# A change to a kernel

A Trainium2 kernel in raw Bass. Each change is traced through the code before it is run; then its result is given, and at the end why.

## The inputs

From the reference program:

~~~python
D_MODEL = 2048
BATCH = 1
SEQ = 256
DEPTH = 1
DEC_BATCH = 8
DEC_SEQ = 1
PAST_LEN = 2048
PAGE_SIZE = 128
MIX_WIDTH = D_MODEL
GLA_WIDTH = MIX_WIDTH // 2
RWKV_WIDTH = MIX_WIDTH - GLA_WIDTH
GLA_HEADS = 4
GLA_DV = GLA_WIDTH // GLA_HEADS
GLA_DK = GLA_DV // 2
GLA_KEY_WIDTH = GLA_HEADS * GLA_DK
GLA_GATE_RANK = 16
GLA_GATE_NORMALIZER = 16.0
GLA_CHUNK = 64
RWKV_HEAD = 64
RWKV_HEADS = RWKV_WIDTH // RWKV_HEAD
RWKV_W_RANK = 64
RWKV_A_RANK = 64
RWKV_G_RANK = 128
GLA_SPLITS = (GLA_KEY_WIDTH, GLA_KEY_WIDTH, GLA_WIDTH, GLA_GATE_RANK, GLA_WIDTH)
RWKV_SPLITS = (RWKV_WIDTH, RWKV_W_RANK, RWKV_WIDTH, RWKV_WIDTH, RWKV_A_RANK, RWKV_G_RANK)
GLA_COLS = sum(GLA_SPLITS)
RWKV_COLS = sum(RWKV_SPLITS)
IN_COLS = GLA_COLS + RWKV_COLS
N_GROUPS = 4
EXPERTS_PER_GROUP = 8
TOP_K_IN_GROUP = 2
EXPERT_FF = 512
NORM_EPS = 1e-6
GLA_NORM_EPS = 1e-5
RWKV_GN_EPS = 64e-5
kernel_name = 'hymba_gla_rwkv7_hmoe_adaln'
~~~

The reference program's inputs, by name, type and shape:

~~~text
x_prompt: float32 [1, 256, 2048]
x_sample: float32 [8, 1, 2048]
state_gla: float32 [1, 8, 4, 128, 256]
state_rwkv: float32 [1, 8, 16, 64, 64]
state_shift: float32 [1, 8, 3328]
c_prompt: float32 [1, 2048]
c_sample: float32 [8, 2048]
w_ada: float32 [1, 2048, 12288]
b_ada: float32 [1, 12288]
norm_mix: float32 [1, 2048]
norm_ffn: float32 [1, 2048]
w_in: float32 [1, 2048, 6416]
gla_gate_w2: float32 [1, 16, 512]
gla_gate_b: float32 [1, 512]
gla_norm: float32 [1, 256]
rwkv_mu: float32 [1, 3328]
rwkv_w0: float32 [1, 1024]
rwkv_w2: float32 [1, 64, 1024]
rwkv_a0: float32 [1, 1024]
rwkv_a2: float32 [1, 64, 1024]
rwkv_g2: float32 [1, 128, 1024]
rwkv_k_k: float32 [1, 1024]
rwkv_k_a: float32 [1, 1024]
rwkv_r_k: float32 [1, 16, 64]
rwkv_gn_w: float32 [1, 1024]
rwkv_gn_b: float32 [1, 1024]
w_out: float32 [1, 2048, 2048]
w_router_group: float32 [1, 2048, 4]
w_router_expert: float32 [1, 2048, 32]
w_exp_gate: float32 [1, 4, 8, 2048, 512]
w_exp_up: float32 [1, 4, 8, 2048, 512]
w_exp_down: float32 [1, 4, 8, 512, 2048]
norm_final: float32 [2048]
w_ada_final: float32 [2048, 4096]
b_ada_final: float32 [4096]
~~~

## The kernel

This version passes the check below. Parts that the changes do not touch are left out, as marked.

~~~python
from contextlib import ExitStack
import numpy as np
import concourse.bass as bass
from concourse import mybir
F32 = mybir.dt.float32
F32R = mybir.dt.float32r
I32 = mybir.dt.int32
ALU = mybir.AluOpType
ACT = mybir.ActivationFunctionType
AX = mybir.AxisListType
P = 128
D = 2048
KD = D // P
NP_ = 256
NS = 8
NT = NP_ + NS
TC = NP_ // P
COND = 1 + NS
CPAD = 32
BANK = 512
# ... lines 21 to 29 left out
NEXP = NG * NE
# ... lines 31 to 36 left out
NPAIRS = NEXP // 2
EPS, GLA_EPS, GN_EPS = 1e-6, 1e-5, 64e-5
# ... lines 39 to 44 left out
M_SH1, M_SC1, M_GT1, M_SH2, M_SC2, M_GT2, M_SHF, M_SCF = range(8)
def hymba_layer(nc, x_prompt, x_sample, state_gla, state_rwkv, state_shift, c_prompt, c_sample,
# ... lines 47 to 50 left out
                y_prompt, y_sample, sg_prompt, sr_prompt, ss_prompt, sg_sample, sr_sample, ss_sample, scratch):
    ctx = ExitStack()
    with ctx:
        sems = {}
        def S(name):
            if name not in sems:
                sems[name] = ctx.enter_context(nc.semaphore(name))
            return sems[name]
# ... lines 59 to 73 stand in the diff
                if name in steps.split():
                    return S(sem), steps.split().index(name) + 1
            raise KeyError(name)
        def sb(name, cols, rows=P, dt=F32):
            return ctx.enter_context(nc.sbuf_tensor(name, [rows, cols], dt))
        sizes = (("ring", (MOE_SLOTS - 1) * RING + KD * NT), ("ht", KD * NT), ("g2", 1024), ("pj", NTILE * NT))
        with ExitStack() as parts:
            ring_r, ht_r, g2_r, pj_r = (parts.enter_context(nc.sbuf_tensor(f"{name}_parts", [P, cols], F32R))
                                  for name, cols in sizes)
        ring, ht_flat, g2, pj_flat = (sb(name, cols) for name, cols in sizes)
        ta = ring[:, MIX_SLOTS * RING:MOE_SLOTS * RING]
        tb = ring[:, 2 * RING:MIX_SLOTS * RING]
        xt_flat = sb("xt", KD * NT)
        xt = xt_flat[:].rearrange("p (k n) -> p k n", n=NT)
        ht = ht_flat[:].rearrange("p (k n) -> p k n", n=NT)
        pj = pj_flat[:].rearrange("p (k n) -> p k n", n=NT)
        mod = sb("mod", 8 * KD * COND)[:].rearrange("p (s k n) -> p s k n", s=8, n=COND)
        vecs = sb("vecs", V_END)
        ident = sb("ident", P)
        ones = sb("ones", P)
# ... lines 94 to 100 left out
        misc = sb("misc", 1040)
# ... lines 102 to 106 left out
        gscale = sb("gscale", KD * COND)[:].rearrange("p (k n) -> p k n", n=COND)
# ... lines 108 to 110 left out
        pb = [ctx.enter_context(nc.psum_tensor(f"pb{i}", [P, BANK], F32)) for i in range(8)]
# ... lines 112 to 180 left out
        SI = 8
# ... lines 182 to 197 left out
        h_tok = room(TC * D).rearrange("p (c k r) -> p c k r", c=TC, r=P)
        xg = room(KD * P).rearrange("p (k s) -> p k s", s=P)
# ... lines 200 to 205 left out
        y_hi, y_lo = (pj_r[:, at[0] + i * D:at[0] + (i + 1) * D] for i in range(2))
        hs_tok = xg.rearrange("p k s -> p (k s)")[0:NS].rearrange("p (k r) -> p k r", r=P)
# ... lines 208 to 211 left out
        assert at[0] + 2 * D <= NTILE * NT
        pwt = g2_r[:, 0:NT]
        h2s = misc[:, 0:KD * NS].rearrange("p (k n) -> p k n", n=NS)
        slot_no = misc[:, 128:256].rearrange("p (a s) -> p a s", a=2)
        own_slot = misc[0:NS, 256:384]
        own_w = comb[:, TC, :]
        eight = misc[:, 384:392]
        acc_s = misc[:, 392:520].rearrange("p (k n) -> p k n", n=NS)
# ... lines 220 to 229 stand in the diff
        def slot(s):
            if s >= MOE_SLOTS:
                return (side_y, side_h)[s - MOE_SLOTS]
            return ring[:, s * RING:(s + 1) * RING]
        def weight_tile(mem, s, m):
            return mem[:, s * RING:(s + 1) * RING].rearrange("p (k c) -> p k c", c=256)[:, :, m * P:(m + 1) * P]
        def ada_src(sec):
            return (w_ada[0, :, sec * D:(sec + 1) * D] if sec < 6 else
                    w_ada_final[:, (sec - 6) * D:(sec - 5) * D]).rearrange("(k p) c -> p k c", p=P)
        x_again = pj_flat[:, TK7 * NT:TK7 * NT + TC * D].rearrange("p (c d) -> p c d", d=D)
        x_kept = mod[:, M_SCF, :, 1:COND]
# ... lines 241 to 251 left out
        def early_slot(j):
            return pj_flat[:, EARLY_AT[j % 3]:EARLY_AT[j % 3] + D]
# ... lines 254 to 267 left out
        def levels(flat, size):
            v = flat.rearrange("p (b n) -> p b n", n=size)
            return v, v[:, :, size // 2 - 1:size // 2].to_broadcast([P, GLA_H * NP_ // size, size])
        GA, XG = 4 * NPAIRS + 2, 2 * NPAIRS + 1
# ... lines 272 to 278 left out
        SH_BANKS = (1, 6, 7, 0)
# ... lines 280 to 286 left out
        EARLY_PER_TILE = (0, 1, 2, 1, 2, 1, 2, 1, 2, 2, 2, 1, 2, 2, 1, 2, 2, 1, 2, 2, 1)
        GROUPS = [slice(c * CH, (c + 1) * CH) for c in range(NCH)] + [slice(NP_, NT)]
        def gn_step(n, i):
            last = NCH - 1
# ... lines 291 to 304 stand in the diff
        R2_SLOTS = (1, 2, 0)
        OUT_SLOTS = (0, 1, 2, 3)
        LEVELS = 8
        @block.sync
        def _(sp):
            def ada_load(sec):
                src = ada_src(sec)
                for i in range(8):
# ... lines 313 to 315 left out
                    sp.dma_start(slot(s).rearrange("p (k c) -> p k c", c=D), src[:, 2 * i:2 * i + 2, :])\
                        .then_inc(S(f"ring_full{s}"), 16)
            sp.dma_start(c_row[0:1, :], c_prompt).then_inc(S("c_in"), 16)
            sp.dma_start(c_row[1:COND, :], c_sample).then_inc(S("c_in"), 16)
# ... lines 320 to 377 left out
            def out_load(i):
# ... lines 379 to 381 left out
                elif s == 3:
                    sp.wait_ge(S("rs_out"), 16 * RD // SI)
                    sp.wait_ge(S("ys_row"), RD // SI)
                    sp.wait_ge(*once("sr_ps"))
# ... lines 386 to 392 left out
            sp.wait_ge(*once("sr_ps"))
            sp.wait_ge(S("ck_s"), 2 * NCH)
            def expert_load(pair, step, s, q):
# ... lines 396 to 401 left out
                sp.dma_start(slot(s).rearrange("p (k f) -> p k f", f=src.shape[2]), src).then_inc(S(f"m_full{s}"), 16)
# ... lines 403 to 427 left out
            with sp.Fori(2, NPAIRS) as i:
                for step in range(STEPS):
                    expert_loads(i, step, i * STEPS + (step - 2))
            sp.wait_ge(*once("cap_ready"))
            count = sp.value_load(most[0:1, 0:1], min_val=0, max_val=NP_)
            with sp.If(count > CAP):
                with sp.Fori(1, PASSES) as ps:
                    with sp.Fori(0, NPAIRS) as i:
                        for step in range(STEPS):
                            expert_loads(i, step, ps * (NPAIRS * STEPS) + i * STEPS + (step - 2))
            for b in (0, 1, 2, 3, 4, 5, 6, 7):
                if b in END_DVE:
                    sp.wait_ge(S("yo_d"), END_DVE.index(b) + 1)
                else:
                    sp.wait_ge(S("yo_p"), END_ACT.index(b) + 1)
                cols = slice((b // 2) * BANK, (b // 2 + 1) * BANK)
# ... lines 444 to 450 stand in the diff
            link = Chain(pool, "consts")
            link(pool.memset(ident[:], 0.0))
            link(pool.memset(bones[:], 0.0))
            link(pool.memset(ones[:], 1.0))
# ... lines 455 to 458 left out
            link(pool.affine_select(out=ident[:], in_=ident[:], compare_op=ALU.not_equal, fill=1.0, base=0,
                                    pattern=[[-1, P]], channel_multiplier=1))
            link(pool.affine_select(out=mstrict[:], in_=ones[:], compare_op=ALU.is_gt, fill=0.0, base=0,
                                    pattern=[[1, P]], channel_multiplier=-1))
            for h in range(2):
                r = slice(RD * h, RD * h + RD)
# ... lines 465 to 472 left out
            pool.dma_start(gl_w, w_in[0, :, D:D + GATE_RANK].rearrange("(k p) c -> p k c", p=P)).then_inc(S("shift_in"), 16)
# ... lines 474 to 513 left out
            pool.tensor_copy(gla_to.rearrange("p (h d) -> p h d", d=P),
                             ident[0:GLA_H, 0:GLA_H].unsqueeze(2).to_broadcast([GLA_H, GLA_H, P])).then_inc(S("consts"), 1)
# ... lines 516 to 519 left out
            for first, last in ((0, 7), (7, 14), (14, 16)):
                at = (pj_flat[:, TWA * NT:TWA * NT + 252], pj_flat[:, TGL * NT:TGL * NT + 252], rstd[:, 0:72])[first // 7]
                at = at.rearrange("p (k c) -> p k c", c=NG + NEXP)
                rows = slice(first * P, last * P)
# ... lines 524 to 548 left out
            for n in range(RD // SI):
                rows = slice(n * SI, (n + 1) * SI)
# ... lines 551 to 563 left out
                pool.dma_start(state_out[:, rows, :], s_).then_inc(S("rs_out"), 16)
                rs_link(pool.tensor_tensor(rt, s_, over_i(vr), ALU.mult))
                sum_keys(rt)
                pool.tensor_copy(y_row[:, rows].unsqueeze(2), rt[:, :, 0:1]).then_inc(S("ys_row"), 1)
# ... lines 568 to 594 left out
            rlink(pool.tensor_copy(own_slot.rearrange("p (a s) -> p a s", a=2)[:, :, 0:NS], ident[0:NS, 0:NS].unsqueeze(1).to_broadcast([NS, 2, NS])))
            for k in range(KD):
# ... lines 597 to 601 left out
                pool.tensor_tensor(u_mid[k % 2][:, NP_:NT], xt[:, k, NP_:NT], gscale[:, k, 1:COND], ALU.mult)\
                    .then_inc(S("um_pool"), 1)
                if k < KD - 1:
                    pool.wait_ge(S("sq_mid"), k + 1)
                    if k == 0:
                        pool.tensor_copy(sq_acc, sq_mid[0]).then_inc(S("sq_acc"), 1)
                    else:
# ... lines 609 to 618 stand in the diff
                pool.tensor_tensor(dst, dst, row, ALU.add).then_inc(S("yo_p"), 1)
        @block.scalar
        def _(act):
            act.wait_ge(S("c_in"), 32)
# ... lines 623 to 625 left out
            rows = [[b_ada[0], b_ada_final],
# ... lines 627 to 632 left out
            for g, group in enumerate(rows):
# ... lines 634 to 650 left out
            def root(n):
                act.wait_ge(S("ms_sum"), n)
                act.activation(rstd, rstd, ACT.Sqrt).then_inc(S("rms_root"), 1)
            def ada(sec):
# ... lines 655 to 659 left out
                act.copy(early_row if sec in (2, 3) else ada_row[:], pb[7][:]).then_inc(S("ada_evac"), 1)
            for k in range(KD):
                act.wait_ge(S("xT_ps"), k + 1)
                act.copy(xt[:, k, :], pb[2 + k % 4][:, 0:NT]).then_inc(S("xT_evac"), 1)
# ... lines 664 to 669 left out
            def upper(q):
                for k in range(4 * q, 4 * q + 4):
                    act.activation(ht[:, k, 0:NP_], ht[:, k, 0:NP_], ACT.Identity, bias=mod[:, M_SH1, k, 0:1],
                                   scale=gscale[:, k, 0:1]).then_inc(S("h_act"), 1)
            def hi(q):
                act.copy(ht_hi[:, 4 * q:4 * q + 4, :], ht[:, 4 * q:4 * q + 4, :]).then_inc(S("h_hi"), 1)
            def weight_hi(t):
# ... lines 677 to 680 left out
                act.copy(w_hi[:, t % 2], weight_tile(ring, in_slot(t), t % 2)).then_inc(S("w_hi"), 1)
            def evac(t):
                act.wait_ge(S("in_ps"), t + 1)
                src, d = pb[t % 2][:, 0:NT], IN_DEST[t]
                if t >= GLA_TILES:
                    act.activation(pj[:, d, :], src, ACT.Identity, scale=om_mu[:, d - TR:d - TR + 1])
                    act.copy(so_raw[:, d - TR, :], src[:, NP_ - 1:NT]).then_inc(S("ev_a"), 1)
# ... lines 688 to 695 left out
            def level_exp(l):
                act.wait_ge(S("lv_d"), l + 1)
                link(act.activation(e_flat, e_flat, ACT.Abs))
                act.activation(e_flat, e_flat, ACT.Exp, scale=-1.0).then_inc(S("lv_e"), 1)
# ... lines 700 to 712 left out
            act.copy(gl_hi, gl_w).then_inc(once("gl_hi")[0], 1)
# ... lines 714 to 746 left out
            def v_out(i):
                act.wait_ge(S("vt_ps"), i + 1)
                act.copy(v_tok[:, i // 2, (i % 2) * BANK:(i % 2 + 1) * BANK], pb[6][:]).then_inc(S("vt_evac"), 1)
# ... lines 750 to 776 left out
            act.copy(k_row, pb[2][0:NS, :]).then_inc(once("ks_evac")[0], 1)
# ... lines 778 to 809 left out
            def rate_out(first, n):
                for i in range(first, first + n):
                    t = i % 8
                    act.wait_ge(S("rs_ps"), i + 1)
                    dst, at = ((t0, V_W0), (rb, V_A0))[i // 8]
# ... lines 815 to 845 left out
            act.activation(gla_row, gla_row, ACT.Sqrt).then_inc(once("gla_root")[0], 1)
# ... lines 847 to 849 left out
            act.activation(kn, pb[7][0:RH, 0:NT], ACT.Sqrt).then_inc(once("kn_root")[0], 1)
# ... lines 851 to 863 left out
            act.activation(sv[:, :, 1, :], t0[:, :, NP_:NT], ACT.Exp, scale=-HALF_E).then_inc(once("sv_w")[0], 1)
# ... lines 865 to 868 left out
            act.copy(ht[:, 0:8, :], o_gla).then_inc(once("gla_moved")[0], 1)
            act.wait_ge(S("ev_a"), GLA_TILES // 2 + 26)
            for b in range(7):
                act.wait_ge(S("so_ps"), b + 1)
                n = min(BANK, RCOLS - b * BANK)
                act.copy(shift_out[:, b * BANK:b * BANK + n], pb[b % 2][0:COND, 0:n]).then_inc(S("so_evac"), 1)
# ... lines 875 to 883 left out
            def out_hi(ks):
                act.copy(ht_hi[:, ks, :], ht[:, ks, :]).then_inc(S("o_hi"), 1)
# ... lines 886 to 889 left out
            def gn_sqrt(n):
                g = GROUPS[n]
                act.wait_ge(S("gn_dve"), gn_step(n, 1))
                act.activation(rb[:, :, g], rb[:, :, g], ACT.Sqrt).then_inc(S("gn_act"), 1)
# ... lines 894 to 897 left out
            for c in range(NCH):
                def inverse_out(l):
                    for hf in range(2):
                        js = slice(4 * hf, 4 * hf + 4)
                        act.wait_ge(S("iv_p"), c * 10 + (2 * l - 1 + hf))
                        act.copy(pm[:, js, :], eight(P_BANKS[hf])[:, 0:4, :]).then_inc(S("iv_pe"), 1)
                def turned_out(i, dst, bank):
                    act.wait_ge(S("ck_v"), c * 3 + (i + 1))
                    act.copy(dst, eight(bank)).then_inc(S("ck_ve"), 1)
# ... lines 907 to 914 left out
                if c == 0:
                    act.wait_ge(*once("sh_rows_ps"))
                    act.copy(sh_turned, pb[6][:]).then_inc(once("sh_rows_ev")[0], 1)
                act.wait_ge(S("ck_u"), c + 1)
                act.copy(um, eight(3)).then_inc(S("ck_ue"), 1)
# ... lines 920 to 926 left out
                for hf in range(2):
                    act.wait_ge(S("ck_sa"), c * 2 + (hf + 1))
                    act.copy(sa[:, 4 * hf:4 * hf + 4, :], eight(P_BANKS[hf])[:, 0:4, :]).then_inc(S("ck_sae"), 1)
                act.wait_ge(S("ck_y"), c * 2 + 2)
                act.copy(y8[:, :, c * CH:(c + 1) * CH], eight(3)).then_inc(S("ck_yev"), 1)
            act.wait_ge(*once("sr_ps"))
            act.copy(sr_new, eight(0)).then_inc(once("sr_evac")[0], 1)
            def out_weight_hi(t):
# ... lines 935 to 938 left out
                act.copy(w_hi[:, m], weight_tile(ring, s, m)).then_inc(S("w_hi"), 1)
            def x_out(k):
                act.wait_ge(S("xT_ps"), KD + k + 1)
                act.copy(xt[:, k, 0:NP_], pb[X_BANKS[k % 2]][:, 0:NP_]).then_inc(S("xT_evac"), 1)
# ... lines 943 to 955 left out
            def mid_parts(k):
# ... lines 957 to 960 left out
                act.activation(sq_mid[k % 2], xt[:, k, :], ACT.Square).then_inc(S("sq_mid"), 1)
# ... lines 962 to 981 left out
            act.activation(ms_all, ms_all, ACT.Sqrt).then_inc(once("ms_root")[0], 1)
            act.wait_ge(*once("lg_ps"))
            act.copy(lg_t, pb[6][0:NG + NEXP, 0:NT]).then_inc(once("lg_evac")[0], 1)
            mid_out(KD - 1)
            def tokens_out(c):
                act.wait_ge(*once("rs_mid"))
                act.wait_ge(S("h2t_evac"), KD)
                act.activation(h_tok[:, c], h_tok[:, c], ACT.Identity, scale=ms_tok[:, c:c + 1]).then_inc(S("h_norm"), 1)
            tokens_out(0)
            act.wait_ge(*once("rt_d1"))
            act.activation(g_exp, g_exp, ACT.Exp).then_inc(once("rt_e1")[0], 1)
            act.wait_ge(*once("rt_d2"))
            act.activation(e2, e2, ACT.Exp).then_inc(once("rt_e2")[0], 1)
            tokens_out(1)
            def sh_out(b):
                act.wait_ge(S("sh_ps"), b + 1)
# ... lines 998 to 1004 stand in the diff
                    k = 4 * b + j
                    last = act.activation(own(xg[:, k:k + 1, :]),
                                          own(pb[GATHER_BANKS[b]][:, j * P:(j + 1) * P].rearrange("p (k s) -> p k s", s=P)),
                                          ACT.Identity, bias=shx[:, k, 0:1])
                last.then_inc(S("m_xga"), 1)
            def moe_act(ps):
                moe_gather_out(ps * GA, 0)
                if isinstance(ps, int):
                    act.wait_ge(*once("cap_ready"))
                    counts["act"] = act.value_load(most[0:1, 0:1], min_val=0, max_val=NP_)
                def pair(i, shift=False):
                    t = ps * NPAIRS + i
# ... lines 1017 to 1019 left out
                    act.wait_ge(S("m_wt"), t + 1)
                    act.copy(pwt[:, 0:NP_], pb[7][:, 0:NP_]).then_inc(S("m_wte"), 1)
                    moe_gather_out(ps * GA + i * 4 + 4, 0)
                    act.wait_ge(S("m_hp"), t + 1)
                    act.copy(hid_t, pb[6][:].rearrange("p (c s) -> p c s", s=P)).then_inc(S("m_ht"), 1)
                    if shift:
                        for b in range(8):
                            sh_out(b)
                    for n in range(4):
                        if n < 3:
                            act.wait_ge(S("m_yb"), t * 3 + n + 1)
                        else:
                            act.wait_ge(S("m_step"), t * STEPS + 6)
                        act.copy(y_hi[:, n * BANK:(n + 1) * BANK], pb[2 + n][:]).then_inc(S("m_yh"), 1)
# ... lines 1034 to 1038 left out
                with act.Fori(SH_PAIR + 1 if isinstance(ps, int) else 0, NPAIRS) as i:
# ... lines 1040 to 1042 left out
            with act.If(count > CAP):
                with act.Fori(1, PASSES) as ps:
                    moe_act(ps)
            act.activation(root_in, root_in, ACT.Sqrt)
# ... lines 1047 to 1059 stand in the diff
                dst, _, c = y_end(b)
                rows = dst.shape[0]
                act.activation(dst, pb[END_BANKS[b % 6]][0:rows, :], ACT.Identity, scale=ms_tok[0:rows, c:c + 1])\
                    .then_inc(S("yo_a"), 1)
        @block.vector
        def _(dve):
# ... lines 1066 to 1069 left out
            dve.tensor_copy(ct[:, :, 0:COND], pb[0][:, 0:KD * COND].rearrange("p (k n) -> p k n", n=COND))\
# ... lines 1071 to 1087 left out
            def rms_start(n):
                dve.wait_ge(S("ms_ps"), n)
                dve.tensor_scalar(rstd, pb[0][:, 0:NT], 1.0 / D, EPS, ALU.mult, ALU.add).then_inc(S("ms_sum"), 1)
# ... lines 1091 to 1103 left out
            def ada(sec):
# ... lines 1105 to 1107 left out
                dst = mod[:, bass.ds(sec, 1)].rearrange("p o (g j) r -> p (o g) j r", g=4)
# ... lines 1109 to 1165 left out
            dve.tensor_copy(x_kept, xt[:, :, NP_:NT]).then_inc(once("x_kept")[0], 1)
# ... lines 1167 to 1321 left out
            dve.reciprocal(gla_row, gla_row).then_inc(once("gla_inv")[0], 1)
# ... lines 1323 to 1337 left out
            dve.reciprocal(kn, kn).then_inc(once("kn_inv")[0], 1)
# ... lines 1339 to 1420 left out
            for c in range(NCH):
# ... lines 1422 to 1443 left out
                if c == 1:
                    dve.tensor_copy(xt[:, :, NP_:NT], x_kept).then_inc(once("x_back")[0], 1)
# ... lines 1446 to 1450 left out
                for l in range(1, 6):
# ... lines 1452 to 1455 left out
                    if l == 5 and c == 0:
                        dve.wait_ge(*once("shx_ps"))
                        dve.tensor_copy(shx, pb[6][:, 0:KD * COND].rearrange("p (k n) -> p k n", n=COND))
                        dve.tensor_copy(shw_e, pb[6][0:NG + NEXP, 256:256 + COND]).then_inc(once("shx_ready")[0], 1)
# ... lines 1460 to 1485 left out
                for hf in range(2):
# ... lines 1487 to 1492 left out
                    dve.tensor_tensor(st[:, js, :], st[:, js, :],
                                      wc[:, js, c:c + 1].to_broadcast([P, 4, CH]), ALU.mult).then_inc(S("ck_s"), 1)
            dve.wait_ge(*once("ys_ps"))
# ... lines 1496 to 1525 left out
            for t in range(KD):
# ... lines 1527 to 1533 left out
                dve.tensor_tensor(xt[:, t, NP_:NT], xt[:, t, NP_:NT], tmp_s, ALU.add).then_inc(S("x1"), 1)
                if t + 2 < KD:
                    out_weight_lo(t + 2)
            for c, bank in enumerate(MS_BANKS):
                m = P if c != TC else NS
                dve.wait_ge(S("ms_ps"), 2 + c)
                dst = ms_tok[0:m, c:c + 1] if c <= TC else rs_own
# ... lines 1541 to 1543 left out
            dve.reciprocal(ms_all, ms_all).then_inc(once("rs_mid")[0], 1)
            dve.wait_ge(*once("rs_mid"))
            dve.wait_ge(*once("lgt_ps"))
# ... lines 1547 to 1560 left out
            dve.tensor_tensor(g_exp, lg[:, :, 0:NG], top_g.unsqueeze(2).to_broadcast([P, 3, NG]), ALU.subtract)\
                .then_inc(once("rt_d1")[0], 1)
# ... lines 1563 to 1569 left out
            dve.tensor_tensor(e2, top_2, top_1, ALU.subtract).then_inc(once("rt_d2")[0], 1)
            dve.wait_ge(*once("rt_e1"))
            link(dve.tensor_reduce(w_1, g_exp, axis=AX.X, op=ALU.add))
            dve.wait_ge(*once("rt_e2"))
# ... lines 1574 to 1582 left out
            dve.tensor_tensor(wide, oh_1.unsqueeze(2).to_broadcast([P, 3, NG, NE]), by_g, ALU.mult).then_inc(once("routed")[0], 1)
            dve.wait_ge(*once("routed"))
            dve.wait_ge(*once("hsx_ps"))
# ... lines 1586 to 1590 left out
            dve.wait_ge(*once("rk_ps"))
            sl = slots[:, :, 0:NEXP]
            link(dve.tensor_reduce(most_f, pb[1][:, 2 * NEXP:3 * NEXP], axis=AX.X, op=ALU.max))
            dve.tensor_copy(most[:, 0:1], most_f).then_inc(once("cap_ready")[0], 1)
# ... lines 1595 to 1604 left out
            def moe_gather_out(ga, b):
                dve.wait_ge(S("m_ga"), ga + (b + 1))
                dve.tensor_tensor(own(xg[:, 4 * b:4 * b + 4, :]), own(pb[GATHER_BANKS[b]][:].rearrange("p (k s) -> p k s", s=P)),
                                  shx[:, 4 * b:4 * b + 4, 0:1].unsqueeze(3).to_broadcast([P, 4, 2, CAP]), ALU.add)\
                    .then_inc(S("m_xgd"), 1)
            def moe_add(t):
                for k in range(KD):
# ... lines 1612 to 1614 left out
                    dve.scalar_tensor_tensor(out=xt[:, k, 0:NP_], in0=out[:, 0:NP_], scalar=mod[:, M_GT2, k, 0:1],
                                             in1=xt[:, k, 0:NP_], op0=ALU.mult, op1=ALU.add).then_inc(S("m_add"), 1)
            def moe_dve(ps):
                if not isinstance(ps, int):
                    dve.tensor_scalar(sl, sl, -float(CAP), None, ALU.add)
                    dve.memset(own_w, 0.0).then_inc(S("m_next"), 1)
                    dve.wait_ge(S("m_next"), ps)
# ... lines 1622 to 1627 stand in the diff
                if isinstance(ps, int):
                    counts["dve"] = dve.value_load(most[0:1, 0:1], min_val=0, max_val=NP_)
                def pair(i):
                    t = ps * NPAIRS + i
# ... lines 1632 to 1635 left out
                    for q in range(2):
                        r = slice(SLOT * q, SLOT * q + SLOT)
# ... lines 1638 to 1646 left out
                    for n in range(4):
                        dve.wait_ge(S("m_yh"), t * 4 + n + 1)
                        cols = slice(n * BANK, (n + 1) * BANK)
                        dve.tensor_tensor(y_lo[:, cols], pb[2 + n][:], y_hi[:, cols].bitcast(F32), ALU.subtract)\
                            .then_inc(S("m_yl"), 1)
                if isinstance(ps, int):
                    pair(0)
                with dve.Fori(1 if isinstance(ps, int) else 0, NPAIRS) as i:
# ... lines 1655 to 1659 left out
                    moe_dve(ps)
            for k in range(KD):
                dve.wait_ge(S("m_last"), k + 1)
                out = pb[LAST_BANKS[k % 3]]
# ... lines 1664 to 1688 stand in the diff
            pe.wait_ge(S("consts"), N_CONSTS)
            pe.wait_ge(*once("c_silu"))
            for k in range(KD):
                last = pe.transpose(pb[0][:, k * COND:(k + 1) * COND], c_row[:, k * P:(k + 1) * P], ident[0:COND, 0:COND])
            last.then_inc(once("cT_ps")[0], 1)
            def sum_squares(n):
                pe.wait_ge(S("norm_sq"), n + 3)
                for k in range(KD):
                    last = pe.matmul(pb[0][:, 0:NT], ones[:], ht[:, k, :], start=(k == 0), stop=(k == KD - 1))
                last.then_inc(S("ms_ps"), 1)
            def ada_piece(sec, i):
# ... lines 1700 to 1708 left out
                w = slot(s).rearrange("p (k c) -> p k c", c=D)
# ... lines 1710 to 1733 left out
            def x_turn(q):
                for k in range(4 * q, 4 * q + 4):
# ... lines 1736 to 1740 left out
                    pe.transpose(bank[:, NP_:NT], x_row[:, k * P:(k + 1) * P], ident[0:NS, 0:NS]).then_inc(S("xT_ps"), 1)
# ... lines 1742 to 2074 left out
            def shift_logits():
# ... lines 2076 to 2078 left out
                pe.matmul(pb[6][0:NS, 36:72], shw_e[:, 1:COND], some, start=True, stop=True).then_inc(once("shw_ps")[0], 1)
# ... lines 2080 to 2225 left out
            last.then_inc(once("sr_ps")[0], 1)
            pe.wait_ge(S("ys_row"), RD // SI)
            pe.transpose(pb[5][0:RD, 0:P], y_row, ident[:]).then_inc(once("ys_ps")[0], 1)
# ... lines 2229 to 2262 left out
            def mid_turn(k):
# ... lines 2264 to 2267 left out
                pe.transpose(pb[7][0:NS, NP_:NP_ + P], u_mid[k % 2][:, NP_:NT], ident[:]).then_inc(S("h2t_ps"), 1)
# ... lines 2269 to 2298 left out
            mid_logits(KD - 1).then_inc(once("lg_ps")[0], 1)
            mid_turn(KD - 1)
            pe.wait_ge(*once("lg_evac"))
            for c in range(3):
                rows = P if c < TC else NS
                last = pe.transpose(pb[2][0:rows, c * 36:(c + 1) * 36], lg_t[:, c * P:c * P + rows], ident[0:36, 0:36])
            last.then_inc(once("lgt_ps")[0], 1)
# ... lines 2306 to 2318 stand in the diff
            pe.wait_ge(S("h2t_evac"), KD)
            for k in range(KD):
                last = pe.transpose(pb[0][:, 128 + k * NS:128 + (k + 1) * NS], hs_tok[:, k, :], ident[0:NS, 0:NS])
            last.then_inc(once("hsx_ps")[0], 1)
            pe.wait_ge(*once("routed"))
            m = [wide[:, c].rearrange("p g e -> p (g e)") for c in range(TC)]
            pe.matmul(pb[1][:, 0:NEXP], mstrict[:], m[0], start=True, stop=True)
            pe.matmul(pb[1][:, NEXP:2 * NEXP], ones[:], m[0], start=True, stop=False)
            pe.matmul(pb[1][:, NEXP:2 * NEXP], mstrict[:], m[1], start=False, stop=True)
            pe.matmul(pb[1][:, 2 * NEXP:3 * NEXP], ones[:], m[0], start=True, stop=False)
            pe.matmul(pb[1][:, 2 * NEXP:3 * NEXP], ones[:], m[1], start=False, stop=True).then_inc(once("rk_ps")[0], 1)
            pe.wait_ge(*once("cap_ready"))
            def moe_gather(b):
                bank = pb[GATHER_BANKS[b]]
                for j in range(4):
                    for c in range(TC):
                        last = pe.matmul(bank[:, j * P:(j + 1) * P], h_tok[:, c, 4 * b + j, :], disp[:, c, :],
# ... lines 2336 to 2373 left out
            def moe_pe(ps):
                pe.wait_ge(S("m_dp"), ps * 17 + 1)
                if not isinstance(ps, int):
                    pe.wait_ge(S("m_hid"), ps * NPAIRS)
# ... lines 2378 to 2385 left out
                def pair(i, first=False, shift=False):
# ... lines 2387 to 2392 left out
                    if not first:
                        pe.wait_ge(S("m_yl"), t * 4)
# ... lines 2395 to 2406 left out
                    for c in range(TC):
                        last = pe.transpose(pb[7][:, c * P:(c + 1) * P], disp[:, c, :], ident[:])
# ... lines 2409 to 2414 left out
                    for c in range(4):
                        last = pe.transpose(pb[6][:, c * P:(c + 1) * P], sg_in_rows[:, c, :], ident[:])
# ... lines 2417 to 2421 left out
                    moe_step(t, 4)
                    if shift:
                        pe.wait_ge(S("m_xga"), xg_out + 3)
# ... lines 2425 to 2433 stand in the diff
                    with pe.Fori(1, SH_PAIR) as i:
                        pair(i)
                    pair(SH_PAIR, shift=True)
                with pe.Fori(SH_PAIR + 1 if isinstance(ps, int) else 0, NPAIRS) as i:
# ... lines 2438 to 2440 left out
            with pe.If(count > CAP):
                with pe.Fori(1, PASSES) as ps:
                    moe_pe(ps)
                pe.wait_ge(S("m_yl"), PASSES * NPAIRS * 4)
            def last_scatter(k):
                pe.wait_ge(S("m_yl"), (NPAIRS - 1) * 4 + k // 4 + 1)
                if k >= 3:
                    pe.wait_ge(S("m_done"), k - 2)
# ... lines 2449 to 2494 stand in the diff
N_MASKS = 8
N_STATE = 160
_OUTS = [("y_prompt", (1, NP_, D)), ("y_sample", (NS, 1, D)), ("sg_prompt", (1, 1, GLA_H, GLA_DK, GLA_DV)),
         ("sr_prompt", (1, 1, RH, RD, RD)), ("ss_prompt", (1, 1, RCOLS)), ("sg_sample", (1, NS, GLA_H, GLA_DK, GLA_DV)),
         ("sr_sample", (1, NS, RH, RD, RD)), ("ss_sample", (1, NS, RCOLS))]
def kernel(**inputs):
# ... lines 2501 to 2504 left out
    for name, value in inputs.items():
        a = np.ascontiguousarray(value)
        arrays[f"in_{name}"] = a
        args[name] = nc.dram_tensor(f"in_{name}", a.shape, mybir.dt.from_np(a.dtype), kind="ExternalInput").ap()
    for name, shape in _OUTS:
        args[name] = nc.dram_tensor(f"out_{name}", shape, F32, kind="ExternalOutput").ap()
# ... lines 2511 to 2514 left out
~~~

## The check

Each version is built for the chip and then run in the instruction-level simulator with its race detector on. The run must end, and the outputs must be finite and agree with the reference within bounds. A version can fail by a data race, a semaphore race, a deadlock, NaN or inf, wrong values, a read of memory that it has not written, or a refusal by the build. The simulator fills memory that was never written with NaN and refuses most reads of bytes that still belong to an earlier tile.

## Change 1, to the kernel above

~~~diff
--- before.py
+++ after.py
@@ -59,15 +59,15 @@
         ONCE = {
             "pe_step": (
                 "cT_ps vec_ps shs_ps gl_ps gz_ps vs_ps kd_ps ks_ps gst_ps os_ps gn_ps kn_ps sv_ps sh_rows_ps shx_ps shw_ps "
-                "sr_ps ys_ps lg_ps lgt_ps hsx_ps rk_ps rs_ps_end "),
+                "sr_ps ys_ps lg_ps lgt_ps hsx_ps rk_ps rs_ps_end rss_ps "),
             "act_step": (
                 "c_silu gl_hi g_ln eg kd_e vs_evac kd_evac ks_evac gst_evac gates_act "
                 "gos_evac gla_sq kk_sq gla_root kn_root rate sv_w gla_moved sv_rest sv_evac sh_rows_ev sr_evac ms_root "
-                "lg_evac rt_e1 rt_e2 sq_s rs_root "),
+                "lg_evac rt_e1 rt_e2 sq_s rs_root rss_root "),
             "dve_step": (
                 "c_zeroed cT_ready vecs_ready h_low gl_lo shs_ready x_kept gl_ready g_z g_log kd kk_raw gla_ms "
                 "gla_inv gla_done kn_inv cw ka kk_done ck_zero shx_ready shw_ready x_back y_all ms_ready rs_mid "
-                "rt_d1 rt_d2 routed cap_ready x2_s u_s rs_sum rs_tok "),
+                "rt_d1 rt_d2 routed cap_ready shs_in_ready x2_s u_s sqs_ready sqs_wide rs_sum rss_sum rs_tok rss_tok "),
         }
         def once(name):
             for sem, steps in ONCE.items():
@@ -220,10 +220,15 @@
         ms_tok = misc[:, 520:523]
         root_in = misc[:, 523:524]
         ms_all, rs_own = misc[:, 520:532], misc[:, 524:532]
-        sh_rows, shs_rows = ht_flat[:, 0:D], ht_flat[0:NS, D:2 * D]
+        sh_rows, shs_rows = ht_flat[:, 0:D], ht_flat[:, D:D + P]
+        shs_in = misc[:, 532:532 + P]
         sq_end = ring[:, 0:KD * NT].rearrange("p (k n) -> p k n", n=NT)
         u_end = ring[:, KD * NT:2 * KD * NT].rearrange("p (k n) -> p k n", n=NT)
-        y_tok, ys_tok = h_tok.rearrange("p c k r -> p c (k r)"), xg.rearrange("p k s -> p (k s)")[0:NS]
+        y_tok, ys_all = h_tok.rearrange("p c k r -> p c (k r)"), xg[:, 0, :]
+        sq_quad = ring[:, 2 * KD * NT:2 * KD * NT + 3 * NP_].rearrange("p (j n) -> p j n", n=NP_)
+        us_all = ring[:, 2 * KD * NT + 3 * NP_:2 * KD * NT + 3 * NP_ + P]
+        sqs_all = ring[:, 2 * KD * NT + 3 * NP_ + P:2 * KD * NT + 3 * NP_ + 2 * P]
+        sqs = ring[:, 2 * KD * NT + 3 * NP_ + 2 * P:2 * KD * NT + 3 * NP_ + 2 * P + NS]
         side_y = pj_flat[:, sg_at + 5 * NT:sg_at + 5 * NT + RING]
         assert sg_at + 5 * NT + RING <= TWA * NT
         side_h = ht_flat[:, 0:RING]
@@ -291,14 +296,13 @@
             return 3 * n + i + 1 if n < last else 3 * last + 2 * i + n - last + 1
         SUM_BANKS = (7, 5)
         END_BANKS = (4, 6, 3, 0, 1, 2)
-        END_DVE = (0, 2, 4, 6, 7, 9, 10, 11)
-        END_ACT = (1, 3, 5, 8)
+        END_DVE = (0, 2, 4, 6, 7, 8)
+        END_ACT = (1, 3, 5)
         def y_end(b):
             if b < 8:
                 cols = slice((b // 2) * BANK, (b // 2 + 1) * BANK)
                 return y_tok[:, b % 2, cols], sh_rows[:, cols], b % 2
-            cols = slice((b - 8) * BANK, (b - 7) * BANK)
-            return ys_tok[:, cols], shs_rows[:, cols], TC
+            return ys_all, shs_rows, TC
         def own(x):
             return x.rearrange("p k (q s) -> p k q s", q=2)[:, :, :, NS:SLOT]
         PIECES = 8
@@ -444,7 +448,7 @@
                 sp.dma_start(y_prompt[0, (b % 2) * P:(b % 2 + 1) * P, cols], y_tok[:, b % 2, cols]).then_inc(S("y_out"), 16)
             sp.wait_ge(S("yo_d"), len(END_DVE))
             sp.wait_ge(S("yo_p"), len(END_ACT))
-            sp.dma_start(y_sample[:, 0, :], ys_tok).then_inc(S("y_out"), 16)
+            sp.dma_start(y_sample[:, 0, :].rearrange("b (k d) -> (b k) d", d=P), ys_all).then_inc(S("y_out"), 16)
             sp.wait_ge(S("y_out"), 144)
         @block.gpsimd
         def _(pool):
@@ -609,10 +613,6 @@
                         pool.wait_ge(S("sq_acc"), k)
                         pool.tensor_tensor(sq_acc, sq_acc, sq_mid[k % 2], ALU.add).then_inc(S("sq_acc"), 1)
             pool.wait_ge(S("state_out"), 48)
-            for k in range(0, KD, 2):
-                pool.wait_ge(S("m_done"), k + 1)
-                pool.tensor_scalar(u_end[:, k, 0:NP_], xt[:, k, 0:NP_], gscale[:, k, 0:1], None, ALU.mult)\
-                    .then_inc(S("u_pool"), 1)
             for i, b in enumerate(END_ACT):
                 pool.wait_ge(S("yo_a"), i + 1)
                 dst, row, _ = y_end(b)
@@ -998,7 +998,7 @@
                 if b < 4:
                     act.copy(sh_rows[:, b * BANK:(b + 1) * BANK], pb[SH_BANKS[b % 4]][:]).then_inc(S("sh_evac"), 1)
                 else:
-                    act.copy(shs_rows[:, (b - 4) * BANK:(b - 3) * BANK], pb[SH_BANKS[b % 4]][0:NS, :]).then_inc(S("sh_evac"), 1)
+                    act.copy(shs_rows, pb[SH_BANKS[b % 4]][:, 0:P]).then_inc(S("sh_evac"), 1)
             def moe_gather_out(ga, b):
                 act.wait_ge(S("m_ga"), ga + (b + 1))
                 for j in range(4):
@@ -1047,13 +1047,14 @@
             for k in range(KD):
                 act.wait_ge(S("m_done"), k + 1)
                 act.activation(sq_end[:, k, 0:NP_], xt[:, k, 0:NP_], ACT.Square).then_inc(S("sq_end"), 1)
-                if k % 2:
-                    act.activation(u_end[:, k, 0:NP_], xt[:, k, 0:NP_], ACT.Identity, scale=gscale[:, k, 0:1])\
-                        .then_inc(S("u_act"), 1)
+                act.activation(u_end[:, k, 0:NP_], xt[:, k, 0:NP_], ACT.Identity, scale=gscale[:, k, 0:1])\
+                    .then_inc(S("u_act"), 1)
             act.wait_ge(*once("x2_s"))
             act.activation(sq_end[:, :, NP_:NT], xt[:, :, NP_:NT], ACT.Square).then_inc(once("sq_s")[0], 1)
             act.wait_ge(*once("rs_sum"))
-            act.activation(ms_tok, ms_tok, ACT.Sqrt).then_inc(once("rs_root")[0], 1)
+            act.activation(ms_tok[:, 0:TC], ms_tok[:, 0:TC], ACT.Sqrt).then_inc(once("rs_root")[0], 1)
+            act.wait_ge(*once("rss_sum"))
+            act.activation(ms_tok[:, TC:3], ms_tok[:, TC:3], ACT.Sqrt).then_inc(once("rss_root")[0], 1)
             act.wait_ge(*once("rs_tok"))
             for b in END_ACT:
                 act.wait_ge(S("yo_ps"), b + 1)
@@ -1622,6 +1623,8 @@
                     dve.wait_ge(S("m_ga"), ps * GA)
                 moe_dispatch(ps * 17, 0)
                 if isinstance(ps, int):
+                    dve.tensor_copy(shs_in.rearrange("p (b k) -> p k b", k=KD), mod[:, M_SHF, :, 1:COND])\
+                        .then_inc(once("shs_in_ready")[0], 1)
                     dve.scalar_tensor_tensor(out=gscale[:, :, :], in0=mod[:, M_SCF], scalar=1.0, in1=vec(V_NFIN, KD, COND),
                                              op0=ALU.add, op1=ALU.mult)
                 moe_gather_out(ps * GA, 1)
@@ -1664,25 +1667,44 @@
                 dve.tensor_tensor(acc_s[:, k, :], acc_s[:, k, :], out[:, NP_:NT], ALU.add)
                 dve.scalar_tensor_tensor(out=xt[:, k, 0:NP_], in0=out[:, 0:NP_], scalar=mod[:, M_GT2, k, 0:1],
                                          in1=xt[:, k, 0:NP_], op0=ALU.mult, op1=ALU.add).then_inc(S("m_done"), 1)
+                j, i = (k - 2) // 4, (k - 2) % 4
+                if k >= 3 and j < 3 and i > 0:
+                    dve.wait_ge(S("sq_end"), k - 1)
+                    if i > 1:
+                        dve.wait_ge(S("sq_quad"), 3 * j + i - 1)
+                    dve.tensor_tensor(sq_quad[:, j], sq_end[:, k - 3, 0:NP_] if i == 1 else sq_quad[:, j],
+                                      sq_end[:, k - 2, 0:NP_], ALU.add).then_inc(S("sq_quad"), 1)
             dve.wait_ge(S("m_done"), KD)
             link(dve.tensor_tensor(acc_s, acc_s, mod[:, M_GT2, :, 1:COND], ALU.mult))
             dve.tensor_tensor(xt[:, :, NP_:NT], xt[:, :, NP_:NT], acc_s, ALU.add).then_inc(once("x2_s")[0], 1)
             dve.wait_ge(*once("x2_s"))
-            dve.tensor_tensor(u_end[:, :, NP_:NT], xt[:, :, NP_:NT], gscale[:, :, 1:COND], ALU.mult).then_inc(once("u_s")[0], 1)
+            dve.tensor_tensor(us_all.rearrange("p (b k) -> p k b", k=KD), xt[:, :, NP_:NT], gscale[:, :, 1:COND], ALU.mult)\
+                .then_inc(once("u_s")[0], 1)
+            dve.wait_ge(*once("sq_s"))
+            dve.tensor_reduce(sqs, sq_end[:, :, NP_:NT].rearrange("p k b -> p b k"), axis=AX.X, op=ALU.add)\
+                .then_inc(once("sqs_ready")[0], 1)
+            dve.wait_ge(*once("sqs_ready"))
+            dve.tensor_copy(sqs_all.rearrange("p (b k) -> p b k", k=KD), sqs.unsqueeze(2).to_broadcast([P, NS, KD]))\
+                .then_inc(once("sqs_wide")[0], 1)
             dve.wait_ge(*once("rs_ps_end"))
             for c in range(TC):
-                dve.tensor_scalar(ms_tok[:, c:c + 1], pb[SUM_BANKS[c]][:, c:c + 1], 1.0 / D, EPS, ALU.mult, ALU.add)
-            dve.tensor_scalar(ms_tok[0:NS, TC:3], pb[7][0:NS, TC:3], 1.0 / D, EPS, ALU.mult, ALU.add)\
-                .then_inc(once("rs_sum")[0], 1)
+                last = dve.tensor_scalar(ms_tok[:, c:c + 1], pb[SUM_BANKS[c]][:, c:c + 1], 1.0 / D, EPS, ALU.mult, ALU.add)
+            last.then_inc(once("rs_sum")[0], 1)
+            dve.wait_ge(*once("rss_ps"))
+            dve.tensor_scalar(ms_tok[:, TC:3], pb[7][:, TC:3], 1.0 / D, EPS, ALU.mult, ALU.add).then_inc(once("rss_sum")[0], 1)
             dve.wait_ge(*once("rs_root"))
-            dve.reciprocal(ms_tok, ms_tok).then_inc(once("rs_tok")[0], 1)
+            dve.reciprocal(ms_tok[:, 0:TC], ms_tok[:, 0:TC]).then_inc(once("rs_tok")[0], 1)
+            dve.wait_ge(*once("rss_root"))
+            dve.reciprocal(ms_tok[:, TC:3], ms_tok[:, TC:3]).then_inc(once("rss_tok")[0], 1)
             dve.wait_ge(*once("rs_tok"))
-            dve.wait_ge(S("sh_evac"), 8)
+            dve.wait_ge(S("sh_evac"), 5)
             for b in END_DVE:
+                if b == 8:
+                    dve.wait_ge(*once("rss_tok"))
                 dve.wait_ge(S("yo_ps"), b + 1)
                 dst, row, c = y_end(b)
-                rows = dst.shape[0]
-                dve.scalar_tensor_tensor(out=dst, in0=pb[END_BANKS[b % 6]][0:rows, :], scalar=ms_tok[0:rows, c:c + 1],
+                w = dst.shape[1]
+                dve.scalar_tensor_tensor(out=dst, in0=pb[END_BANKS[b % 6]][:, 0:w], scalar=ms_tok[:, c:c + 1],
                                          in1=row, op0=ALU.mult, op1=ALU.add).then_inc(S("yo_d"), 1)
         @block.tensor
         def _(pe):
@@ -2306,13 +2328,11 @@
             def sh_turn(b):
                 if b >= 4:
                     pe.wait_ge(S("sh_evac"), b - 3)
-                for j in range(4):
-                    k = 4 * (b % 4) + j
-                    if b < 4:
-                        last = pe.matmul(pb[SH_BANKS[b % 4]][:, j * P:(j + 1) * P], mod[:, M_SHF, k, 0:1].to_broadcast([P, P]),
-                                         ident[:], start=True, stop=True)
-                    else:
-                        last = pe.transpose(pb[SH_BANKS[b % 4]][0:NS, j * P:(j + 1) * P], mod[:, M_SHF, k, 1:COND], ident[:])
+                    last = pe.transpose(pb[SH_BANKS[b % 4]][:, 0:P], shs_in, ident[:])
+                else:
+                    for j in range(4):
+                        last = pe.matmul(pb[SH_BANKS[b % 4]][:, j * P:(j + 1) * P],
+                                         mod[:, M_SHF, 4 * b + j, 0:1].to_broadcast([P, P]), ident[:], start=True, stop=True)
                 last.then_inc(S("sh_ps"), 1)
             pe.wait_ge(S("x1"), KD)
             pe.wait_ge(*once("ms_ready"))
@@ -2425,9 +2445,9 @@
                         pe.wait_ge(S("m_xgd"), xg_out + 3)
                         for b in range(4):
                             sh_turn(b)
-                        for b in range(4, 8):
-                            sh_turn(b)
-                        pe.wait_ge(S("sh_evac"), 8)
+                        pe.wait_ge(*once("shs_in_ready"))
+                        sh_turn(4)
+                        pe.wait_ge(S("sh_evac"), 5)
                     moe_step(t, 5)
                 if isinstance(ps, int):
                     pair(0, first=True)
@@ -2449,46 +2469,54 @@
                 out = pb[LAST_BANKS[k % 3]][:, 0:NT]
                 pe.matmul(out, y_lo[:, k * P:(k + 1) * P], pwt, start=True, stop=False)
                 pe.matmul(out, y_hi[:, k * P:(k + 1) * P], pwt, start=False, stop=True).then_inc(S("m_last"), 1)
+            def last_sums(x, start, stop):
+                for c in range(TC):
+                    last = pe.matmul(pb[SUM_BANKS[c]][:, c:c + 1], x[:, c * P:(c + 1) * P], ones[:, 0:1], start=start, stop=stop)
+                return last
+            def last_quad(j):
+                pe.wait_ge(S("sq_quad"), 3 * j + 3)
+                last_sums(sq_quad[:, j], j == 0, False)
             def last_squares(k):
                 pe.wait_ge(S("sq_end"), k + 1)
-                for c in range(TC):
-                    last = pe.matmul(pb[SUM_BANKS[c]][:, c:c + 1], sq_end[:, k, c * P:(c + 1) * P], ones[:, 0:1],
-                                     start=(k == 0), stop=(k == KD - 1))
-                return last
+                return last_sums(sq_end[:, k, 0:NP_], False, k == KD - 1)
             def last_turn(b):
                 q, c = (b // 2, b % 2) if b < 8 else (b - 8, TC)
                 if c == TC:
                     pe.wait_ge(*once("u_s"))
                 else:
-                    pe.wait_ge(S("u_pool"), 2 * q + 2)
-                    pe.wait_ge(S("u_act"), 2 * q + 2)
+                    pe.wait_ge(S("u_act"), 4 * q + 4)
                 if b >= 6:
                     before = b - 6
                     if before in END_DVE:
                         pe.wait_ge(S("yo_d"), END_DVE.index(before) + 1)
                     else:
                         pe.wait_ge(S("yo_a"), END_ACT.index(before) + 1)
-                m = P if b < 8 else NS
-                for j in range(4):
-                    last = pe.transpose(pb[END_BANKS[b % 6]][0:m, j * P:(j + 1) * P], u_end[:, 4 * q + j, c * P:c * P + m], ident[:])
+                if c == TC:
+                    last = pe.transpose(pb[END_BANKS[b % 6]][:, 0:P], us_all, ident[:])
+                else:
+                    for j in range(4):
+                        last = pe.transpose(pb[END_BANKS[b % 6]][:, j * P:(j + 1) * P], u_end[:, 4 * q + j, c * P:(c + 1) * P], ident[:])
                 last.then_inc(S("yo_ps"), 1)
-            LAG = 3
-            for k in range(KD + LAG):
-                if k < KD:
-                    last_scatter(k)
-                if k >= LAG:
-                    last_squares(k - LAG)
+            for k in range(KD):
+                last_scatter(k)
                 if k in (8, 9):
                     last_turn(k - 8)
                 if k == 12:
-                    pe.wait_ge(S("m_yl"), (NPAIRS - 1) * 4 + 2)
+                    pe.wait_ge(S("m_yl"), NPAIRS * 4 + 2)
                     last_turn(2)
-            pe.wait_ge(*once("sq_s"))
-            for k in range(KD):
-                last = pe.matmul(pb[7][0:NS, TC:3], sq_end[:, k, NP_:NT], ones[:, 0:1], start=(k == 0), stop=(k == KD - 1))
+                if k in (7, 11):
+                    last_quad(k // 4 - 1)
+            last_quad(2)
+            for k in range(12, KD):
+                last = last_squares(k)
             last.then_inc(once("rs_ps_end")[0], 1)
             pe.wait_ge(S("m_done"), KD)
-            for b in range(3, 12):
+            last_turn(3)
+            last_turn(4)
+            pe.wait_ge(*once("sqs_wide"))
+            pe.wait_ge(*once("rs_sum"))
+            pe.matmul(pb[7][:, TC:3], sqs_all, ones[:, 0:1], start=True, stop=True).then_inc(once("rss_ps")[0], 1)
+            for b in range(5, 9):
                 last_turn(b)
 N_VEC = 2 + 11 + 7 + 1
 N_CONSTS = 12
~~~

### Trace

1. The hunks, in order.
- Hunk 1: new steps rss_ps (pe_step), rss_root (act_step), and shs_in_ready, sqs_ready, sqs_wide, rss_sum, rss_tok (dve_step).
- Hunk 2: shs_rows becomes 128 x 128 in ht_flat; shs_in is misc[:, 532:660]; ys_all is xg[:, 0, :]; sq_quad, us_all, sqs_all, sqs lie in ring past 2 * KD * NT.
- Hunk 3: END_DVE and END_ACT shrink to nine blocks; block 8 is the samples.
- Hunk 4: the y_sample store reads ys_all.
- Hunk 5: Pool loses its u_end loop and u_pool.
- Hunk 6: sh_out(4) copies 128 columns.
- Hunk 7: ACT makes every u_end slice; its root is split.
- Hunk 8: DVE fills shs_in.
- Hunk 9: DVE adds quads, sample sums, split roots, and sh_evac 5.
- Hunk 10: sh_turn(4) is one transpose.
- Hunk 11: PE waits shs_in_ready and sh_evac 5.
- Hunk 12: the PE tail, with last_quad, a different m_yl constant at k == 12, and rss_ps.

2. once() steps. Values follow list position, so each engine must increment in list order. DVE runs cap_ready, shs_in_ready, x2_s, u_s, sqs_ready, sqs_wide, rs_sum, rss_sum, rs_tok, rss_tok, and the list has that order. ACT runs sq_s, rs_root, rss_root. PE runs rs_ps_end, then rss_ps. All three agree.

3. shs_in. Is it written before the transpose? `dve.tensor_copy(shs_in...)` increments shs_in_ready, and PE has `pe.wait_ge(*once("shs_in_ready"))` before sh_turn(4). The columns (b k) give sample b, block k; the transpose makes partition b * 16 + k hold 128 features. misc[:, 532:660] is past ms_all, which ends at 532, and inside 1040 columns; other users of misc in left-out lines cannot be judged.

4. The sh count. b = 4 waits sh_evac 1 and reuses SH_BANKS[0] = 1, evacuated by sh_out(0). Five sh_out calls would give 5. The printed ACT line is `for b in range(8): sh_out(b)`, outside every hunk. sh_out(b) waits sh_ps >= b + 1; is there a producer for sh_ps 6?

5. In the shift pair PE runs sh_turn(0..3) and, after the change, sh_turn(4), so sh_ps is incremented 5 times. ACT's `if shift: for b in range(8): sh_out(b)` has no line in any hunk; line 1024's context is unchanged. sh_out(5) starts with `act.wait_ge(S("sh_ps"), b + 1)`, that is sh_ps >= 6. The printed sh_turn calls are only those in the shift pair, and `pe.wait_ge(S("sh_evac"), 5)` lets PE go on without adding any.

6. What follows on ACT: it stops inside pair SH_PAIR before its `for n in range(4)` copies, so m_yh gets no more increments. DVE's `dve.wait_ge(S("m_yh"), t * 4 + n + 1)` then never passes, m_yl stalls, and PE stalls at m_yl in the next pair. As printed, this is a hang. Whether an omitted line changes the range cannot be seen: the loop itself is printed as `range(8)`, and it is shown as part of the original, so it remains.

7. Now the PE tail constant. m_yl is raised by DVE once per n, four per pair, so pass 0 gives NPAIRS * 4. In last_scatter the wait is `(NPAIRS - 1) * 4 + k // 4 + 1`: k = 0 gives NPAIRS * 4 - 3, k = 8 gives NPAIRS * 4 - 1, k = 15 gives NPAIRS * 4, the final total. At k == 12 the new line is `pe.wait_ge(S("m_yl"), NPAIRS * 4 + 2)`, two above that total. The old value, NPAIRS * 4 - 2, was the last pair's n = 1, which frees pb[3], the bank of END_BANKS[2].

8. Can anything raise it further? Only under `count > CAP`, where the wait after the passes is PASSES * NPAIRS * 4. With 256 tokens, two experts each out of 32, the mean load is 16; SLOT is 64 and NS 8 by the `own` view over two halves of 128, so CAP is 56. Exceeding it is possible only with strong skew. Without it DVE has finished its pairs and sits in the tail at `dve.wait_ge(S("m_last"), k + 1)`; PE is stuck after last_scatter(12), m_last stays at 13, and DVE waits for 14. ACT waits on m_done 14. So this place hangs on its own on the ordinary path, independently of step 5.

9. The quads. At DVE k = 3: j = 0, i = 1, sq_end 0 and 1 added after sq_end >= 2. k = 4 and 5 add slices 2 and 3, with sq_quad waits 1 and 2. k = 7 starts j = 1; k = 13 ends j = 2 with sq_quad 9. PE's last_quad(0) at k = 7 needs 3, reached by DVE k = 5, which needs m_last 6, already issued. last_quad(1) at k = 11 needs 6, from DVE k = 9. These make no cycle. Slices 12 to 15 go through last_squares, so all sixteen are summed once.

10. The sums. start is True only for j == 0, in banks 7 and 5, and stop falls at k = 15. The rss matmul with start in pb[7] clears that bank's bits, but the sums' group there has already had its stop at k = 15, so no partial sum is lost and the PSUM page's rule on a second first_mm is respected; PE also first waits rs_sum, so its write to that bank comes after DVE's read. Both columns TC:3 of width 1 are written on all 128 partitions, since sqs_all has each sample repeated KD times.

11. Removed u_pool: its only printed wait, in last_turn, became `S("u_act"), 4 * q + 4`. ACT increments u_act for every k; last_turn(0) at k = 8 needs 4 slices, and m_done 4 comes from scatters already issued. The weight slots depend on RING, which is left out, so the overlap of us_all and sq_quad with them cannot be settled.

12. The tail's turns. Block 6 waits yo_d 1 (block 0), 7 waits yo_a 1 (block 1), 8 waits yo_d 2 (block 2), and DVE reaches block 8 last with rss_tok done. Pool adds rows for 1, 3, 5 only. The store waits for six and three, consistent.

13. Step 5 needs one correction of confidence: sh_out's head and the loop are both printed, but the diff's line offsets do not touch the loop, while DVE and PE were both moved from 8 to 5. The loop over 8 would also repeat the 128-column copy. Either way the outcome has the same kind. The m_yl wait of step 7 rests wholly on changed printed lines: a count that pass 0 cannot reach. The forecast is a hang: ACT short of sh_ps in the shift pair if the loop stands, and otherwise PE at k == 12 unless an expert overflows CAP.

Verdict before the run: it deadlocks (chance of passing: 3 in 100).

### Result

The version deadlocked.

~~~text
DeadlockException: Deadlock detected!
simulate(): machine quiescent with 32 timeline(s) still parked — deadlock:
  core 0 I-1086: parked on SemWait { wait: SyncWait { sync_type: semaphore, id: 168, ant_name: Some("yo_a"), wait_mode: sem_ge_imm, wait_value: Some(1), wait_reg: None }, receive_overhead_ns: 35 }
  core 0 I-11645: parked on SemWait { wait: SyncWait { sync_type: semaphore, id: 248, ant_name: Some("m_yl"), wait_mode: sem_ge_reg, wait_value: None, wait_reg: Some("PE_tmp_11642") }, receive_overhead_ns: 29 }
[cut]
~~~

## Trying a fix

Steps 5 and 6 name this: PE's `m_yl` wait takes its value from register `PE_tmp_11642`, as a `Fori` pair does; Pool's `yo_a` 1 follows. ACT's line is cut. `range(8)` must match five turns. Steps 7 and 8 give the hidden tail fault, `NPAIRS * 4 + 2`.

~~~diff
--- before.py
+++ after.py
@@ -1024,5 +1024,5 @@
                     act.copy(hid_t, pb[6][:].rearrange("p (c s) -> p c s", s=P)).then_inc(S("m_ht"), 1)
                     if shift:
-                        for b in range(8):
+                        for b in range(5):
                             sh_out(b)
                     for n in range(4):
@@ -2503,5 +2503,5 @@
                     last_turn(k - 8)
                 if k == 12:
-                    pe.wait_ge(S("m_yl"), NPAIRS * 4 + 2)
+                    pe.wait_ge(S("m_yl"), (NPAIRS - 1) * 4 + 2)
                     last_turn(2)
                 if k in (7, 11):
~~~

ACT then takes exactly the five `sh_ps` increments that PE makes and goes on to its `m_yh` copies, and the tail asks for two below the final `m_yl` total. Both consumers have producers. What remains is the unseen part: other users of `misc` from column 532 and of the ring past `2 * KD * NT`, which could show as a race. That is a modest risk, so a pass is likely. Chance of passing: 85 in 100.

The patched version passed the check.

The pass confirms that both waits now have producers. It cures the printed faults, adds no order beyond what they need, and takes back no part of the change but the `m_yl` constant at `k == 12`. The `k == 12` hunk was not tested alone, so the run does not prove that it was needed; the loop hunk was not run alone either. The patched version was not run on a chip.

## Why change 1 failed

The rule is from the code: a wait on a count that no instruction can produce never ends. In the original kernel eight `sh_turn` calls fed ACT's loop of eight, and the old wait at `k == 12` lay two below the total that pass 0 gives `m_yl`. The same rule covers both lines, the second as long as no expert overflows `CAP`, since further passes would raise `m_yl` beyond that total. A chip would hang as well, by the same code.

The trace in hindsight. The forecast was right. Steps 4 to 6 decided it, and the register wait in the message fits the stall that step 6 foresaw in the next pair.

Step 13's "would also repeat the 128-column copy" is false: `sh_out(5)` waits for `sh_ps` 6 before its copy, so no sixth copy happens.

Steps 7 and 8 named a second fault that the printed lines bear out; the patched version has `(NPAIRS - 1) * 4 + 2`. In the failing run PE did not get that far, so that hang was not seen. Step 11 left the `RING` overlap open; the check of the patched version, which passed, reported no fault there.

To carry over. When a change lowers how often one engine runs a numbered step, recount every wait on that step's semaphore, inside loops and outside them, including lines that the diff does not touch. When a change alters the count in a wait, compare the new count with the total that the producers reach by then without passing that wait.
